# A change to a kernel

A Trainium2 kernel in Tile for eight cores. Each change is traced through the code before it is run; then its result is given, and at the end why.

## The inputs

From the reference program:

~~~python
D_MODEL = 2048
BATCH = 1
SEQ = 512
DEPTH = 1
N_META = 16
W_A = D_MODEL
H_A = 16
HD_A = W_A // H_A
CONV_A = 4
LRU_C = 8.0
W_B = D_MODEL
CONV_B = 31
EPS = 1e-6
SPLIT_SIZES = (W_A, W_A, W_B, W_B, W_B, D_MODEL, D_MODEL)
N_IN = sum(SPLIT_SIZES)
SPLIT_IDX = tuple(int(v) for v in np.cumsum(SPLIT_SIZES)[:-1])
kernel_name = "hybrid_rglru_conformer_conv_block"
_drawn_inputs = setup_float32
def setup_float32(seed: int = 0) -> dict:
    key = jax.random.key(0)
    ks = jax.random.split(key, 24)
    f32 = jnp.float32
    nrm = lambda k, shape, s: (jax.random.normal(k, shape, f32) * s).astype(f32)
    x = jax.random.normal(ks[0], (BATCH, SEQ, D_MODEL), f32)
    meta = nrm(ks[1], (N_META, D_MODEL), 1.0)
    norm_g = 1.0 + nrm(ks[2], (DEPTH, D_MODEL), 0.05)
    w_in = nrm(ks[3], (DEPTH, D_MODEL, N_IN), D_MODEL ** -0.5)
    conv_a_w = nrm(ks[4], (DEPTH, CONV_A, W_A), CONV_A ** -0.5)
    conv_a_b = nrm(ks[5], (DEPTH, W_A), 0.02)
    w_rg = nrm(ks[6], (DEPTH, H_A, HD_A, HD_A), HD_A ** -0.5)
    b_rg = nrm(ks[7], (DEPTH, W_A), 0.02)
    w_ig = nrm(ks[8], (DEPTH, H_A, HD_A, HD_A), HD_A ** -0.5)
    b_ig = nrm(ks[9], (DEPTH, W_A), 0.02)
    a_c = jax.random.uniform(ks[10], (DEPTH, W_A), f32, 0.9, 0.999)
    s = a_c ** (1.0 / LRU_C)
    lru_lambda = jnp.log(s) - jnp.log1p(-s)
    conv_b_w = nrm(ks[11], (DEPTH, CONV_B, W_B), CONV_B ** -0.5)
    conv_b_b = nrm(ks[12], (DEPTH, W_B), 0.02)
    ln_b_g = 1.0 + nrm(ks[13], (DEPTH, W_B), 0.05)
    ln_b_b = nrm(ks[14], (DEPTH, W_B), 0.02)
    w_proj_a = nrm(ks[15], (DEPTH, W_A, D_MODEL), W_A ** -0.5)
    w_proj_b = nrm(ks[16], (DEPTH, W_B, D_MODEL), W_B ** -0.5)
    w_out = nrm(ks[17], (DEPTH, D_MODEL, D_MODEL), D_MODEL ** -0.5)
    final_g = 1.0 + nrm(ks[18], (D_MODEL,), 0.05)
    return {"x": x, "meta": meta, "norm_g": norm_g, "w_in": w_in,
            "conv_a_w": conv_a_w, "conv_a_b": conv_a_b, "w_rg": w_rg, "b_rg": b_rg,
            "w_ig": w_ig, "b_ig": b_ig, "lru_lambda": lru_lambda,
            "conv_b_w": conv_b_w, "conv_b_b": conv_b_b, "ln_b_g": ln_b_g, "ln_b_b": ln_b_b,
            "w_proj_a": w_proj_a, "w_proj_b": w_proj_b, "w_out": w_out, "final_g": final_g}
def setup_float32(seed=0):
    import zlib
    import numpy as np
    out = dict(_drawn_inputs(seed))
    spreads = {}
    factors = {'norm_g': 2.763,
     'b_rg': 32.829,
     'b_ig': 26.697,
     'conv_b_b': 8.0,
     'ln_b_g': 4.932,
     'ln_b_b': 8.0}
    for name, (base, spread) in spreads.items():
        noise = np.random.default_rng([zlib.crc32(name.encode()), seed]).standard_normal(out[name].shape)
        drawn = base * np.exp(spread * noise) if base else spread * noise
        out[name] = __import__('jax').numpy.asarray(drawn.astype(out[name].dtype))
    for name, factor in factors.items():
        out[name] = (out[name] * factor).astype(out[name].dtype)
    return out
def setup_inputs():
    return {k: jnp.asarray(v).astype(jnp.bfloat16) for k, v in setup_float32(0).items()}
~~~

## The kernel

This version passes the check below.

~~~python
import concourse.bass as bass
from concourse import mybir
from concourse.masks import make_identity
BF = mybir.dt.bfloat16
F32 = mybir.dt.float32
ACTF = mybir.ActivationFunctionType
ALU = mybir.AluOpType
SH = ("core_a", "core_b", "hbm")
EPS = 1e-6
def input_shard_spec():
    last2 = (None, SH)
    last3 = (None, None, SH)
    return {
        "x": (None, SH, None), "meta": (SH, None),
        "conv_a_w": last3, "conv_a_b": last2, "b_rg": last2, "b_ig": last2,
        "lru_lambda": last2, "conv_b_w": last3, "conv_b_b": last2,
        "ln_b_g": last2, "ln_b_b": last2,
        "w_rg": (None, SH, None, None), "w_ig": (None, SH, None, None),
        "w_proj_a": last3, "w_proj_b": last3, "w_out": last3,
        "final_g": (SH,),
    }
def kernel(tc, ins, outs):
    nc = tc.nc
    E = mybir.EngineType
    out = outs[0][0]
    x = ins["x"][0]
    w_in = ins["w_in"][0].rearrange("(k p) n -> p k n", p=128)
    pid = nc.sync.partition_id()
    mult, add, sub, amax = ALU.mult, ALU.add, ALU.subtract, ALU.max
    V, A, T = nc.vector, nc.scalar, nc.tensor
    scr_p = nc.dram_tensor("scr_p", [256, 544], BF).ap()
    scr_x = nc.dram_tensor("scr_x", [8, 64, 256], BF).ap()
    a2a_x = nc.dram_tensor("a2a_x", [512, 256], BF).ap()
    scr_y = nc.dram_tensor("scr_y", [2, 128], F32).ap()
    I32 = mybir.dt.int32
    NR = 4
    ND = 31 - 4 * NR
    with tc.sbuf_pool(name="sb", bufs=1) as sb, tc.sbuf_pool(name="wp", bufs=5) as wp, \
            tc.sbuf_pool(name="tmp", bufs=2) as tmp, tc.sbuf_pool(name="slot", bufs=7) as slot, \
            tc.psum_pool(name="ps", bufs=8) as pp:
        def bank(shape, dt=F32):
            return pp.tile(shape, dt, name="b")
        def sl16(rows=128, cols=2048):
            return slot.tile([128, 2160], BF, name="s")[0:rows, 0:cols]
        def sl32(n):
            return slot.tile([128, 2160], BF, name="s")[:].bitcast(F32)[:, 0:2 * n].rearrange("p (i t) -> p i t", i=2)
        g_rstd = sb.tile([128, 8, 66], F32, name="g_rstd")
        KP = [(0, 2), (2, 4), (4, 8), (8, 12), (12, 16)]
        g_x = [sb.tile([128, 8, 66 * (b - a)], BF, name=f"g_x{a}") for a, b in KP]
        g_st = sb.tile([128, 8, 8], F32, name="g_st")
        g_ya = [sb.tile([128, 8, 512], BF, name=f"g_ya{c}") for c in range(2)]
        g_yb = [sb.tile([128, 8, 512], BF, name=f"g_yb{c}") for c in range(2)]
        g_m = [sb.tile([128, 8, 256], BF, name=f"g_m{c}") for c in range(3)]
        g_m3 = [sb.tile([128, 8, 128], BF, name=f"g_m3{i}") for i in range(2)]
        g_f = [sb.tile([128, 8, 129], F32, name=f"g_f{c}") for c in range(3)]
        g_f3 = [sb.tile([128, 8, 128], BF, name=f"g_f3{i}") for i in range(2)]
        g_s3 = sb.tile([128, 8, 2], F32, name="g_s3")
        dsts = [g_rstd, g_st, g_s3] + g_x + g_ya + g_yb + g_m + g_m3 + g_f + g_f3
        xown = sl16(66)
        gq = sb.tile([16, 128], BF, name="gq")
        prm = sb.tile([11 + ND, 256], BF, name="prm")
        wrg = sb.tile([128, 2, 128], BF, name="wrg")
        wig = sb.tile([128, 2, 128], BF, name="wig")
        fg = sb.tile([128, 256], BF, name="fg")
        def wpart(t, s, k0, k1):
            nc.sync.dma_start(out=t[:, k0:k1, :], in_=w_in[:, k0:k1, bass.ds(pid * 256 + 2048 * s, 256)])
        wt = {}
        def wnew(n):
            wt[n] = wp.tile([128, 16, 256], BF, name="w")
            return wt[n]
        def wproj(n, src):
            nc.sync.dma_start(out=wnew(n)[:], in_=ins[src][0].rearrange("(k p) n -> p k n", p=128))
        with tc.collective(replica_groups=[list(range(8))], shared_outs=[t[:] for t in dsts] + [a2a_x], sems=23) as cc, \
                tc.manual_schedule(engines={E.PE, E.DVE, E.Activation, E.Pool, E.SP}):
            nsem = [0]
            def gather(dst, src):
                i = nsem[0]
                nsem[0] += 1
                inc = cc.remote_dma_broadcast_einops(dst[:], src, remote_sem=cc.sems[i],
                                                     repeat="R p f -> S p R f")
                cc.wait_inc(cc.sems[i], inc, acquire=[dst[:]])
            nc.sync.dma_start(out=xown[0:64, 0:512], in_=x[:, 0:512])
            A.dma_start(out=gq[:], in_=ins["norm_g"][0].rearrange("(k p) -> k p", p=128))
            A.dma_start(out=xown[64:66, :], in_=ins["meta"][:, :])
            A.dma_start(out=xown[0:64, 512:2048], in_=x[:, 512:2048])
            vecs = ["conv_a_b", "b_rg", "b_ig", "lru_lambda", "conv_b_b", "ln_b_g", "ln_b_b"]
            def vec(eng, j):
                eng.dma_start(out=prm[4 + j:5 + j, :], in_=ins[vecs[j]][:, :])
            A.dma_start(out=prm[0:4, :], in_=ins["conv_a_w"][0])
            A.dma_start(out=prm[11:11 + ND, :], in_=ins["conv_b_w"][0, 4 * NR:31, :])
            w = wnew("gb")
            for q in range(2):
                wpart(w, 3, 4 * q, 4 * q + 4)
            wz = tmp.tile([128, 512], BF, name="zz")
            V.memset(wz[:], 0.0)
            ident = sb.tile([128, 128], BF, name="ident")
            make_identity(nc, ident[:])
            onesf = sb.tile([66, 128], F32, name="onesf")
            V.memset(onesf[:], 1.0)
            onec = sb.tile([128, 1], BF, name="onec")
            V.memset(onec[:], 1.0)
            epsc = sb.tile([128, 1], F32, name="epsc")
            V.memset(epsc[:], EPS)
            identf = sb.tile([66, 66], F32, name="identf")
            V.tensor_copy(identf[:], ident[0:66, 0:66])
            E4 = sb.tile([128, 32], BF, name="E4")
            for j in range(4):
                V.tensor_copy(E4[32 * j:32 * j + 32, :], ident[32 * j:32 * j + 32, 32 * j:32 * j + 32])
            A.preload_act_table(ACTF.Sqrt)
            p = sb.tile([128, 2, 544], BF, name="p")
            xaz = sb.tile([128, 2, 531], BF, name="xaz")
            nc.gpsimd.memset(p[:, :, 0:14], 0.0)
            nc.gpsimd.memset(p[:, :, 542:544], 0.0)
            nc.gpsimd.memset(xaz[:, :, 0:3], 0.0)
            for j in range(4):
                vec(nc.gpsimd, j)
            warm = bank([128, 512])
            for _ in range(7):
                T.matmul(warm[:], wz[:, 0:128], wz[:], start=True, stop=True)
            gT = sb.tile([128, 16], BF, name="gT")
            send = sl16(128, 1056).rearrange("p (k t) -> p k t", k=16)
            gps = bank([128, 16], BF)
            T.transpose(gps[:], gq[:], ident[0:16, 0:16])
            V.tensor_copy(gT[:], gps[:])
            for q, (k0, k1) in enumerate(KP):
                n = k1 - k0
                tp = bank([128, n, 66], BF)
                for d in range(n):
                    T.transpose(tp[:, d, :], xown[:, 128 * (k0 + d):128 * (k0 + d) + 128], ident[0:66, 0:66])
                V.tensor_tensor(send[:, k0:k1, :], tp[:],
                                gT[:, k0:k1].unsqueeze(2).broadcast_to([128, n, 66]), mult)
                gather(g_x[q], send[:, k0:k1, :].rearrange("p k t -> p (k t)"))
                if q in (1, 4):
                    nc.sync.dma_start(out=scr_y[0:1, 0:33].bitcast(BF), in_=send[0:1, k0, :])
                if q == 1:
                    wpart(w, 3, 8, 12)
                    wpart(w, 3, 12, 16)
            wpart(wnew("vb"), 2, 0, 8)
            wpart(wt["vb"], 2, 8, 16)
            for n, sx in (("xa", 0), ("sa", 1)):
                wpart(wnew(n), sx, 0, 16)
            for _ in range(11):
                T.matmul(warm[:, 0:256], wz[:, 0:128], wz[:, 0:256], start=True, stop=True)
            ss = sb.tile([66, 1], F32, name="ss")
            rs0 = sb.tile([66, 1], F32, name="rs0")
            rs1 = sb.tile([66, 1], F32, name="rs1")
            diag = sb.tile([66, 66], F32, name="diag")
            rown = sb.tile([128, 66], F32, name="rown")
            A.activation(sl16(66), xown, ACTF.Square, accum_out=ss[:])
            A.activation(rs0[:], ss[:], ACTF.Sqrt, bias=epsc[0:66, :], scale=1.0 / 2048)
            for j in range(4, 7):
                vec(A, j)
            V.reciprocal(rs1[:], rs0[:])
            V.tensor_scalar(diag[:], identf[:], rs1[:], None, mult)
            def gx(k):
                q = [j for j in range(5) if KP[j][0] <= k < KP[j][1]][0]
                return g_x[q], 66 * (k - KP[q][0])
            def hx(k, h):
                t, o = gx(k)
                return t[:, 4 * h:4 * h + 4, o:o + 66]
            def hfull(k):
                t, o = gx(k)
                return t[:, :, o:o + 64]
            pr = sb.tile([128, 2, 11 + ND], F32, name="pr")
            lam = pr[:, :, 7]
            sp4 = sb.tile([128, 2], F32, name="sp4")
            sp4n = sb.tile([128, 2], F32, name="sp4n")
            ab = sb.tile([128, 2], F32, name="ab")
            mx = sb.tile([128, 2], F32, name="mx")
            hb = sb.tile([128, 2, 2], F32, name="hb")
            def params():
                prps = bank([128, 2, 32], BF)
                for i in range(2):
                    T.transpose(prps[:, i, 0:11 + ND], prm[:, 128 * i:128 * i + 128], ident[0:11 + ND, 0:11 + ND])
                V.tensor_copy(pr[:], prps[:, :, 0:11 + ND])
                V.tensor_scalar(mx[:], lam, -1.0, 0.0, mult, amax)
                V.scalar_tensor_tensor(ab[:], lam, -1.0, lam, mult, amax)
                A.activation(ab[:], ab[:], ACTF.Exp, scale=-1.0)
                A.activation(ab[:], ab[:], ACTF.Ln, bias=1.0)
                V.tensor_tensor(sp4[:], ab[:], mx[:], add)
                V.tensor_scalar(sp4[:], sp4[:], 4.0, None, mult)
                V.tensor_scalar(sp4n[:], sp4[:], -1.0, None, mult)
                V.tensor_scalar(hb[:], pr[:, :, 5:7], 0.5, None, mult)
                V.tensor_scalar(pr[:, :, 11:11 + ND], pr[:, :, 11:11 + ND], 0.5, None, mult)
            gps4 = [[bank([128, 264]) for _ in range(2)] for _ in range(2)]
            for q, (k0, k1) in enumerate(KP):
                for i in range(2):
                    for h in range(2):
                        for k in range(k0, k1):
                            T.matmul(gps4[i][h][:], wt["gb"][:, k, 128 * i:128 * i + 128], hx(k, h),
                                     start=(k == 0), stop=(k == 15))
                if q == 3:
                    params()
                if q == 1:
                    rps = bank([128, 66])
                    T.matmul(rps[:], onesf[:], diag[:], start=True, stop=True)
                    V.tensor_copy(rown[:], rps[:])
                    gather(g_rstd, rown[:])
            nc.gpsimd.dma_start(out=wrg[:], in_=ins["w_rg"][0].rearrange("h i j -> i h j"))
            nc.gpsimd.dma_start(out=wig[:], in_=ins["w_ig"][0].rearrange("h i j -> i h j"))
            cw = sl16(8).rearrange("s (j n) -> s j n", j=4)[:, :, 0:256]
            V.memset(cw, 0.0)
            nc.gpsimd.dma_start(out=cw[0:7, :, :], in_=ins["conv_b_w"][0, 0:28, :].rearrange("(s j) n -> s j n", j=4))
            nc.gpsimd.dma_start(out=cw[7:8, 0:3, :], in_=ins["conv_b_w"][:, 28:31, :])
            nc.gpsimd.dma_start(out=fg[:], in_=ins["final_g"][:].partition_broadcast(128))
            cwq = sl16(8, 1024).rearrange("s (q j c) -> s q j c", q=8, j=4)
            nc.gpsimd.tensor_copy(cwq.rearrange("s q j c -> s j q c"), cw.rearrange("s j (q c) -> s j q c", c=32))
            def zfull(name, i):
                r = []
                for h in range(2):
                    ps = bank([128, 264])
                    for k in range(16):
                        T.matmul(ps[:], wt[name][:, k, 128 * i:128 * i + 128],
                                 hx(k, h), start=(k == 0), stop=(k == 15))
                    r.append(ps)
                return r
            def zmm(name, i, mid=None):
                ps = bank([128, 512])
                for k in range(16):
                    T.matmul(ps[:], wt[name][:, k, 128 * i:128 * i + 128],
                             hfull(k), start=(k == 0), stop=(k == 15))
                    if k == 7 and mid:
                        mid()
                return ps
            def evac(pss, dst):
                for h in range(2):
                    v = pss[h][:].rearrange("p (r t) -> p r t", r=4)
                    rs = g_rstd[:, 4 * h:4 * h + 4, :]
                    V.tensor_tensor(dst[:, 16 + 256 * h:272 + 256 * h].rearrange("p (r t) -> p r t", r=4),
                                    v[:, :, 0:64], rs[:, :, 0:64], mult)
                    V.tensor_tensor(dst[:, 8 * h:8 * h + 8].rearrange("p (r t) -> p r t", r=4),
                                    v[:, :, 64:66], rs[:, :, 64:66], mult)
            def evacp(pss, dst):
                for h in range(2):
                    V.tensor_tensor(dst[:, 264 * h:264 * h + 264], pss[h][:],
                                    g_rstd[:, 4 * h:4 * h + 4, :].rearrange("p r t -> p (r t)"), mult)
            def xmul(dst, ps):
                V.tensor_tensor(dst.rearrange("p (r t) -> p r t", r=8), ps[:].rearrange("p (r t) -> p r t", r=8),
                                g_rstd[:, :, 0:64], mult)
            tg = sl32(528)
            def gbpost(i):
                evacp(gps4[i], tg[:, i, :])
                A.activation(tg[:, i, :], tg[:, i, :], ACTF.Tanh, scale=0.5)
            gbpost(0)
            gbpost(1)
            vz = sl16(128, 1056).rearrange("p (i t) -> p i t", i=2)
            x4 = [None, None]
            def vbpost(vps, i):
                evacp(vps, vz[:, i, :])
                tv, vv = (t[:, i, :].rearrange("p (r t) -> p r t", r=8) for t in (tg, vz))
                V.scalar_tensor_tensor(p[:, i, 30:542].rearrange("p (r t) -> p r t", r=8), tv[:, :, 0:64], 1.0,
                                       vv[:, :, 0:64], add, mult)
                V.scalar_tensor_tensor(p[:, i, 14:30].rearrange("p (r t) -> p r t", r=8), tv[:, :, 64:66], 1.0,
                                       vv[:, :, 64:66], add, mult)
                nc.sync.dma_start(out=scr_p[128 * i:128 * i + 128, :], in_=p[:, i, :])
                x4[i] = sl16(128, 2160).rearrange("p (g t) -> p g t", g=4)
                for j in range(4):
                    nc.sync.dma_start(out=x4[i][32 * j:32 * j + 32, :, :],
                                in_=scr_p[128 * i:128 * i + 128, :].rearrange("(g c) t -> c g t", c=32)[:, :, j:j + 540])
            cacc = sb.tile([128, 2, 512], F32, name="cacc")
            def dtap(i, k):
                src = p[:, i, 4 * NR + k:4 * NR + k + 512]
                if k == 0:
                    A.activation(cacc[:, i, :], src, ACTF.Identity, bias=pr[:, i, 8:9], scale=pr[:, i, 11:12])
                else:
                    V.scalar_tensor_tensor(cacc[:, i, :], src, pr[:, i, 11 + k:12 + k], cacc[:, i, :], mult, add)
            vbpost(zfull("vb", 0), 0)
            dtap(0, 0)
            nc.sync.dma_start(out=scr_x.rearrange("s t f -> t s f"), in_=x.rearrange("t (s f) -> t s f", s=8))
            vps1 = zfull("vb", 1)
            early = min(5, ND)
            for k in range(1, early):
                dtap(0, k)
            wtps = bank([128, 8, 8], BF)
            for q in range(8):
                T.transpose(wtps[:, q, :], cwq[:, q, :, :].rearrange("s j c -> s (j c)"), ident[0:8, 0:8])
            wtab = sb.tile([128, 8 * NR], BF, name="wtab")
            lhsW = sb.tile([128, 8 * NR, 32], BF, name="lhsW")
            vbpost(vps1, 1)
            dtap(1, 0)
            V.tensor_scalar(wtab[:].rearrange("p (q s) -> p q s", q=8), wtps[:, :, 0:NR], 0.5, None, mult)
            nc.gpsimd.tensor_tensor(lhsW[:], E4[:].unsqueeze(1).broadcast_to([128, 8 * NR, 32]),
                                    wtab[:].unsqueeze(2).broadcast_to([128, 8 * NR, 32]), mult)
            for n, sx in (("sb", 4), ("ma", 5), ("mb", 6)):
                wpart(wnew(n), sx, 0, 16)
            yc = sb.tile([128, 2, 512], BF, name="yc")
            ysq = sb.tile([128, 2, 512], BF, name="ysq")
            order = []
            late = [(0, k) for k in range(early, ND)]
            for k in range(1, ND):
                order.append((1, k))
                if late:
                    order.append(late.pop(0))
            def dtaps(n):
                for _ in range(min(n, len(order))):
                    dtap(*order.pop(0))
            xc = sb.tile([128, 2, 528], BF, name="xc")
            accs = sl32(528)
            prod = sl32(528)
            def conva(xps, i):
                evac(xps, xaz[:, i, 3:531])
                A.activation(accs[:, i, :], xaz[:, i, 0:528], ACTF.Identity, bias=pr[:, i, 4:5], scale=pr[:, i, 0:1])
                for k in range(1, 4):
                    A.activation(prod[:, k % 2, :], xaz[:, i, k:k + 528], ACTF.Copy, scale=pr[:, i, k:k + 1])
                    nc.gpsimd.tensor_tensor(xc[:, i, :] if k == 3 else accs[:, i, :], accs[:, i, :],
                                            prod[:, k % 2, :], add)
            xps0 = zfull("xa", 0)
            dtaps(2)
            conva(xps0, 0)
            dtaps(7)
            conva(zfull("xa", 1), 1)
            dtaps(8)
            i = nsem[0]
            nsem[0] += 1
            inc = cc.remote_dma_broadcast_einops(a2a_x.flatten(), scr_x.flatten(), remote_sem=cc.sems[i],
                                                 rearrange="R (S c) -> S (R c)")
            cc.wait_inc(cc.sems[i], inc, acquire=[a2a_x])
            tr = sl32(528)
            ti = sl32(528)
            aa = sl32(528)
            wproj("pa", "w_proj_a")
            xres = sb.tile([128, 4, 256], BF, name="xres")
            cps = [bank([128, 512]) for _ in range(2)]
            for i in range(2):
                for s in range(NR):
                    for g in range(4):
                        q = 4 * i + g
                        T.matmul(cps[i][32 * g:32 * g + 32, :], lhsW[:, NR * q + s, :],
                                 x4[i][:, g, 4 * s:4 * s + 512], start=(s == 0), stop=(s == NR - 1),
                                 tile_position=(0, 32 * g))
            a2 = sl32(528)
            th = tr
            def gate_pre(ps):
                zz = tmp.tile([128, 512], BF, name="zz")
                t1 = tmp.tile([128, 512], F32, name="t1")
                xmul(zz[:], ps)
                A.activation(t1[:], zz[:], ACTF.Tanh, scale=0.5)
                return zz, t1
            def gate_post(r, i, zt):
                V.scalar_tensor_tensor(r[:, i, :], zt[1][:], 1.0, zt[0][:], add, mult)
            sa2 = sb.tile([128, 2, 512], BF, name="sa2")
            sb2 = sb.tile([128, 2, 512], BF, name="sb2")
            sa0 = zmm("sa", 0)
            for i in range(2):
                for (wg, dst, bi) in ((wrg, tr, 0), (wig, ti, 1)):
                    for h in range(2):
                        ps = bank([128, 264])
                        T.matmul(ps[:], wg[:, i, :], xc[:, i, 264 * h:264 * h + 264], start=True, stop=True)
                        A.activation(dst[:, i, 264 * h:264 * h + 264], ps[:], ACTF.Tanh,
                                     bias=hb[:, i, bi:bi + 1], scale=0.5)
            def lru1(i):
                A.activation(aa[:, i, :], tr[:, i, :], ACTF.Exp, bias=sp4n[:, i:i + 1], scale=sp4n[:, i:i + 1])
                A.activation(th[:, i, :], tr[:, i, :], ACTF.Tanh, bias=sp4[:, i:i + 1], scale=sp4[:, i:i + 1])
                A.activation(a2[:, i, :], aa[:, i, :], ACTF.Square)
                A.activation(th[:, i, :], th[:, i, :], ACTF.Relu)
                A.activation(a2[:, i, :], a2[:, i, :], ACTF.Identity, bias=1.0)
                A.activation(ti[:, i, :], ti[:, i, :], ACTF.Identity, bias=1.0)
                nc.gpsimd.tensor_tensor(a2[:, i, :], a2[:, i, :], th[:, i, :], mult)
                nc.gpsimd.tensor_tensor(ti[:, i, :], ti[:, i, :], xc[:, i, :], mult)
            zsa = [gate_pre(sa0)]
            dtaps(8)
            lru1(0)
            zsa.append(gate_pre(zmm("sa", 1)))
            wproj("pb", "w_proj_b")
            nc.sync.dma_start(out=xres[:], in_=a2a_x.rearrange("(c t) e -> t c e", t=128))
            lru1(1)
            for i in range(2):
                while any(t[0] == i for t in order):
                    dtaps(1)
                V.tensor_tensor(yc[:, i, :], cps[i][:], cacc[:, i, :], add)
                A.activation(ysq[:, i, :], yc[:, i, :], ACTF.Square)
            st = sb.tile([128, 8], F32, name="st")
            sps = bank([128, 4, 2])
            def lnstats():
                for c in range(4):
                    for j, src in enumerate((yc, ysq)):
                        for i in range(2):
                            T.matmul(sps[:, c, j:j + 1], src[:, i, 128 * c:128 * c + 128], onec[:],
                                     start=(i == 0), stop=(i == 1))
            sb0ps = zmm("sb", 0)
            sb1ps = zmm("sb", 1, lnstats)
            V.tensor_copy(st[:], sps[:].rearrange("p c j -> p (c j)"))
            gather(g_st, st[:])
            for i in range(2):
                gate_post(sa2, i, zsa[i])
            for i in range(2):
                A.activation(a2[:, i, :], a2[:, i, :], ACTF.Sqrt)
            A.preload_act_table(ACTF.Tanh)
            zsb = [gate_pre(sb0ps), gate_pre(sb1ps)]
            hh = sl32(528)
            for i in range(2):
                nc.gpsimd.tensor_tensor(ti[:, i, :], ti[:, i, :], a2[:, i, :], mult)
            sst = sb.tile([128, 8], F32, name="sst")
            mv = sb.tile([128, 4, 2], F32, name="mv")
            var = sb.tile([128, 4], F32, name="var")
            t4 = sb.tile([128, 4], F32, name="t4")
            rsm = sb.tile([128, 8], F32, name="rsm")
            rhi = sb.tile([128, 8], BF, name="rhi")
            rlo = sb.tile([128, 8], BF, name="rlo")
            V.tensor_reduce(sst[:], g_st[:].rearrange("p r f -> p f r"), mybir.AxisListType.X, add)
            V.tensor_scalar(mv[:].rearrange("p c j -> p (c j)"), sst[:], 1.0 / 2048, None, mult)
            mean, ex2 = mv[:, :, 0], mv[:, :, 1]
            V.tensor_tensor(var[:], mean, mean, mult)
            V.tensor_tensor(var[:], ex2, var[:], sub)
            V.tensor_scalar(var[:], var[:], 0.0, EPS, amax, add)
            y = rsm[:, 0:4]
            V.tensor_scalar(t4[:].bitcast(I32), var[:].bitcast(I32), 1, None, ALU.logical_shift_right)
            V.tensor_scalar(y.bitcast(I32), t4[:].bitcast(I32), -1, 0x5F3759DF, mult, add)
            for _ in range(2):
                V.scalar_tensor_tensor(t4[:], y, -0.5, y, mult, mult)
                V.tensor_tensor(t4[:], t4[:], var[:], mult)
                V.scalar_tensor_tensor(y, t4[:], 1.5, y, add, mult)
            V.tensor_tensor(rsm[:, 4:8], mean, y, mult)
            V.tensor_copy(rhi[:], rsm[:])
            V.tensor_tensor(rlo[:], rsm[:], rhi[:], sub)
            ya = sb.tile([128, 2, 2, 256], BF, name="ya")
            def yout(h):
                sl = slice(256 * h, 256 * h + 256)
                V.scalar_tensor_tensor(ya[:, h, :, :], hh[:, :, 16 + 256 * h:272 + 256 * h], 0.25,
                                       sa2[:, :, sl], mult, mult)
                gather(g_ya[h], ya[:, h, :, :].rearrange("p i t -> p (i t)"))
            for i in range(2):
                V.tensor_tensor_scan(hh[:, i, :], aa[:, i, :], ti[:, i, :], 0.0, mult, add)
            yout(0)
            rb = [bank([128, 512]) for _ in range(2)]
            def rbcast():
                for j in range(2):
                    for c in range(4):
                        for n, r in enumerate((rhi, rlo)):
                            T.matmul(rb[j][:, 128 * c:128 * c + 128],
                                     r[:, 4 * j + c:4 * j + c + 1].broadcast_to([128, 128]), ident[:],
                                     start=(n == 0), stop=(n == 1))
            tma = sl32(512)
            tmb = sl32(512)
            def mgate(t, i, ps):
                xmul(t[:, i, :], ps)
                A.activation(t[:, i, :], t[:, i, :], ACTF.Tanh, scale=0.5)
            ma0 = zmm("ma", 0)
            rbcast()
            ma1 = zmm("ma", 1)
            yb = sb.tile([128, 2, 2, 256], BF, name="yb")
            def lnout(h, between=None):
                v = tmp.tile([128, 2, 256], F32, name="v")
                tv = tmp.tile([128, 512], F32, name="t1")[:].rearrange("p (i t) -> p i t", i=2)
                sl = slice(256 * h, 256 * h + 256)
                V.tensor_tensor(v[:], yc[:, :, sl], rb[0][:, sl].unsqueeze(1).broadcast_to([128, 2, 256]), mult)
                V.tensor_tensor(v[:], v[:], rb[1][:, sl].unsqueeze(1).broadcast_to([128, 2, 256]), sub)
                if between:
                    between()
                for i in range(2):
                    A.activation(v[:, i, :], v[:, i, :], ACTF.Identity, bias=pr[:, i, 10:11], scale=pr[:, i, 9:10])
                A.activation(tv, v[:], ACTF.Tanh, scale=0.5)
                V.scalar_tensor_tensor(v[:], tv, 1.0, v[:], add, mult)
                V.scalar_tensor_tensor(yb[:, h, :, :], v[:], 0.25, sb2[:, :, sl], mult, mult)
                gather(g_yb[h], yb[:, h, :, :].rearrange("p i t -> p (i t)"))
            def silu_sb():
                for i in range(2):
                    gate_post(sb2, i, zsb[i])
            wproj("wo", "w_out")
            lnout(0, silu_sb)
            mgate(tma, 0, ma0)
            mgate(tma, 1, ma1)
            yout(1)
            mb0 = zmm("mb", 0)
            lnout(1)
            mgate(tmb, 0, mb0)
            mgate(tmb, 1, zmm("mb", 1))
            A.preload_act_table(ACTF.Sqrt)
            m1 = sl32(512)
            def PY(n, c, i):
                g = (g_ya, g_yb)[n == "pb"]
                hs = slice(128 * (c % 2), 128 * (c % 2) + 128)
                gy = g[c // 2][:].rearrange("p r (i t) -> p (r i) t", i=2)
                il = (0, 1) if i is None else (i,)
                ps = bank([128, len(il), 128])
                for j, ii in enumerate(il):
                    for k in range(16):
                        T.matmul(ps[:, j, :], wt[n][:, k, 128 * ii:128 * ii + 128], gy[:, k, hs],
                                 start=(k == 0), stop=(k == 15))
                return ps, slice(il[0], il[-1] + 1), slice(128 * c, 128 * c + 128)
            def PA(c):
                ps, il, sl = PY("pa", c, None)
                V.scalar_tensor_tensor(m1[:, il, sl], tma[:, il, sl], 1.0, ps[:], add, mult)
            def PB(c, i, dst):
                ps, il, sl = PY("pb", c, i)
                mm = tmp.tile([128, 2, 128], BF, name="mm")
                V.scalar_tensor_tensor(tmb[:, il, sl], tmb[:, il, sl], 1.0, ps[:], add, mult)
                V.tensor_tensor(mm[:, il, :], m1[:, il, sl], tmb[:, il, sl], add)
                gather(dst, mm[:, il, :].rearrange("p i t -> p (i t)"))
            def W(c):
                gm = g_m[c][:].rearrange("p r (i t) -> p (r i) t", i=2)
                ps = bank([128, 256])
                for k in range(16):
                    T.matmul(ps[:], gm[:, k, :], wt["wo"][:, k, :], start=(k == 0), stop=(k == 15))
                h = tmp.tile([128, 256], F32, name="h")
                V.scalar_tensor_tensor(h[:], ps[:], 0.5, xres[:, c, :], mult, add)
                pk = tmp.tile([128, 129], F32, name="pk")
                V.tensor_tensor(pk[:, 0:128].bitcast(BF), h[:], fg[:], mult)
                jk = tmp.tile([128, 256], BF, name="jk")
                A.activation(jk[:], h[:], ACTF.Square, accum_out=pk[:, 128:129])
                gather(g_f[c], pk[:])
            def F(c):
                fs = tmp.tile([128, 1], F32, name="fs")
                V.tensor_reduce(fs[:], g_f[c][:, :, 128:129].rearrange("p r o -> p (r o)"),
                                mybir.AxisListType.X, add)
                A.activation(fs[:], fs[:], ACTF.Sqrt, bias=epsc[:], scale=1.0 / 2048)
                V.reciprocal(fs[:], fs[:])
                o = sl16().rearrange("p (r f) -> p r f", r=8)
                for q in range(2):
                    rs = slice(4 * q, 4 * q + 4)
                    V.tensor_scalar(o[:, rs, :], g_f[c][:, rs, 0:128].bitcast(BF), fs[:], None, mult)
                    nc.sync.dma_start(out=out[128 * c:128 * c + 128, 1024 * q:1024 * q + 1024],
                                      in_=o[:, rs, :].rearrange("p r f -> p (r f)"))
            def W3():
                ss3 = tmp.tile([128, 2], F32, name="ss3")
                hs = tmp.tile([128, 256], F32, name="h")
                pk = tmp.tile([128, 2, 128], BF, name="pk3")
                jk = tmp.tile([128, 256], BF, name="jk")
                for e in range(2):
                    cs = slice(128 * e, 128 * e + 128)
                    ps = bank([128, 128])
                    for i in range(2):
                        for r in range(8):
                            T.matmul(ps[:], g_m3[i][:, r, :], wt["wo"][:, 2 * r + i, cs],
                                     start=(i == 0 and r == 0), stop=(i == 1 and r == 7))
                    V.scalar_tensor_tensor(hs[:, cs], ps[:], 0.5, xres[:, 3, cs], mult, add)
                    A.activation(jk[:, cs], hs[:, cs], ACTF.Square, accum_out=ss3[:, e:e + 1])
                    V.tensor_tensor(pk[:, e, :], hs[:, cs], fg[:, cs], mult)
                    if e == 1:
                        gather(g_s3, ss3[:])
                    gather(g_f3[e], pk[:, e, :])
            def F3():
                fs = tmp.tile([128, 1], F32, name="fs")
                V.tensor_reduce(fs[:], g_s3[:].rearrange("p r o -> p (r o)"), mybir.AxisListType.X, add)
                A.activation(fs[:], fs[:], ACTF.Sqrt, bias=epsc[:], scale=1.0 / 2048)
                V.reciprocal(fs[:], fs[:])
                o = sl16().rearrange("p (r e f) -> p r e f", r=8, e=2)
                V.tensor_scalar(o[:, :, 0, :], g_f3[0][:], fs[:], None, mult)
                for q, eng in ((0, nc.sync), (1, A)):
                    rs = slice(4 * q, 4 * q + 4)
                    V.tensor_scalar(o[:, rs, 1, :], g_f3[1][:, rs, :], fs[:], None, mult)
                    eng.dma_start(out=out[384:512, 1024 * q:1024 * q + 1024], in_=o[:, rs, :, :].rearrange("p r e f -> p (r e f)"))
            PA(0)
            PB(0, None, g_m[0])
            PA(1)
            PB(1, None, g_m[1])
            W(0)
            PA(2)
            F(0)
            W(1)
            PB(2, None, g_m[2])
            F(1)
            PA(3)
            for i in range(2):
                PB(3, i, g_m3[i])
            W(2)
            W3()
            F(2)
            F3()
~~~

## The check

Each version is built for the chip and then run in the instruction-level simulator with its race detector on. The run must end, and the outputs must be finite and agree with the reference within bounds. A version can fail by a data race, a semaphore race, a deadlock, NaN or inf, wrong values, a read of memory that it has not written, or a refusal by the build. The simulator fills memory that was never written with NaN and refuses most reads of bytes that still belong to an earlier tile. Tile gives a tile its slot at its first write; tiles of one tag take their slots in the order in which the code first writes them, while other ready work may be reordered; a deadlock over slots is found when the kernel is built.

## Change 1, to the kernel above

~~~diff
--- before.py
+++ after.py
@@ -168,6 +168,7 @@
             ab = sb.tile([128, 2], F32, name="ab")
             mx = sb.tile([128, 2], F32, name="mx")
             hb = sb.tile([128, 2, 2], F32, name="hb")
+            lnh = sb.tile([128, 2, 2], F32, name="lnh")
             def params():
                 prps = bank([128, 2, 32], BF)
                 for i in range(2):
@@ -181,6 +182,7 @@
                 V.tensor_scalar(sp4[:], sp4[:], 4.0, None, mult)
                 V.tensor_scalar(sp4n[:], sp4[:], -1.0, None, mult)
                 V.tensor_scalar(hb[:], pr[:, :, 5:7], 0.5, None, mult)
+                V.tensor_scalar(lnh[:], pr[:, :, 9:11], 0.5, None, mult)
                 V.tensor_scalar(pr[:, :, 11:11 + ND], pr[:, :, 11:11 + ND], 0.5, None, mult)
             gps4 = [[bank([128, 264]) for _ in range(2)] for _ in range(2)]
             for q, (k0, k1) in enumerate(KP):
@@ -271,16 +273,10 @@
             early = min(5, ND)
             for k in range(1, early):
                 dtap(0, k)
-            wtps = bank([128, 8, 8], BF)
-            for q in range(8):
-                T.transpose(wtps[:, q, :], cwq[:, q, :, :].rearrange("s j c -> s (j c)"), ident[0:8, 0:8])
             wtab = sb.tile([128, 8 * NR], BF, name="wtab")
             lhsW = sb.tile([128, 8 * NR, 32], BF, name="lhsW")
             vbpost(vps1, 1)
             dtap(1, 0)
-            V.tensor_scalar(wtab[:].rearrange("p (q s) -> p q s", q=8), wtps[:, :, 0:NR], 0.5, None, mult)
-            nc.gpsimd.tensor_tensor(lhsW[:], E4[:].unsqueeze(1).broadcast_to([128, 8 * NR, 32]),
-                                    wtab[:].unsqueeze(2).broadcast_to([128, 8 * NR, 32]), mult)
             for n, sx in (("sb", 4), ("ma", 5), ("mb", 6)):
                 wpart(wnew(n), sx, 0, 16)
             yc = sb.tile([128, 2, 512], BF, name="yc")
@@ -305,6 +301,12 @@
                     nc.gpsimd.tensor_tensor(xc[:, i, :] if k == 3 else accs[:, i, :], accs[:, i, :],
                                             prod[:, k % 2, :], add)
             xps0 = zfull("xa", 0)
+            wtps = bank([128, 8, 8], BF)
+            for q in range(8):
+                T.transpose(wtps[:, q, :], cwq[:, q, :, :].rearrange("s j c -> s (j c)"), ident[0:8, 0:8])
+            V.tensor_scalar(wtab[:].rearrange("p (q s) -> p q s", q=8), wtps[:, :, 0:NR], 0.5, None, mult)
+            nc.gpsimd.tensor_tensor(lhsW[:], E4[:].unsqueeze(1).broadcast_to([128, 8 * NR, 32]),
+                                    wtab[:].unsqueeze(2).broadcast_to([128, 8 * NR, 32]), mult)
             dtaps(2)
             conva(xps0, 0)
             dtaps(7)
@@ -341,13 +343,14 @@
             sa2 = sb.tile([128, 2, 512], BF, name="sa2")
             sb2 = sb.tile([128, 2, 512], BF, name="sb2")
             sa0 = zmm("sa", 0)
-            for i in range(2):
+            def gates(i):
                 for (wg, dst, bi) in ((wrg, tr, 0), (wig, ti, 1)):
                     for h in range(2):
                         ps = bank([128, 264])
                         T.matmul(ps[:], wg[:, i, :], xc[:, i, 264 * h:264 * h + 264], start=True, stop=True)
                         A.activation(dst[:, i, 264 * h:264 * h + 264], ps[:], ACTF.Tanh,
                                      bias=hb[:, i, bi:bi + 1], scale=0.5)
+            gates(0)
             def lru1(i):
                 A.activation(aa[:, i, :], tr[:, i, :], ACTF.Exp, bias=sp4n[:, i:i + 1], scale=sp4n[:, i:i + 1])
                 A.activation(th[:, i, :], tr[:, i, :], ACTF.Tanh, bias=sp4[:, i:i + 1], scale=sp4[:, i:i + 1])
@@ -360,7 +363,8 @@
             zsa = [gate_pre(sa0)]
             dtaps(8)
             lru1(0)
-            zsa.append(gate_pre(zmm("sa", 1)))
+            sa1 = zmm("sa", 1, lambda: gates(1))
+            zsa.append(gate_pre(sa1))
             wproj("pb", "w_proj_b")
             nc.sync.dma_start(out=xres[:], in_=a2a_x.rearrange("(c t) e -> t c e", t=128))
             lru1(1)
@@ -378,6 +382,7 @@
                             T.matmul(sps[:, c, j:j + 1], src[:, i, 128 * c:128 * c + 128], onec[:],
                                      start=(i == 0), stop=(i == 1))
             sb0ps = zmm("sb", 0)
+            zsb = [gate_pre(sb0ps)]
             sb1ps = zmm("sb", 1, lnstats)
             V.tensor_copy(st[:], sps[:].rearrange("p c j -> p (c j)"))
             gather(g_st, st[:])
@@ -386,7 +391,6 @@
             for i in range(2):
                 A.activation(a2[:, i, :], a2[:, i, :], ACTF.Sqrt)
             A.preload_act_table(ACTF.Tanh)
-            zsb = [gate_pre(sb0ps), gate_pre(sb1ps)]
             hh = sl32(528)
             for i in range(2):
                 nc.gpsimd.tensor_tensor(ti[:, i, :], ti[:, i, :], a2[:, i, :], mult)
@@ -422,6 +426,7 @@
             for i in range(2):
                 V.tensor_tensor_scan(hh[:, i, :], aa[:, i, :], ti[:, i, :], 0.0, mult, add)
             yout(0)
+            zsb.append(gate_pre(sb1ps))
             rb = [bank([128, 512]) for _ in range(2)]
             def rbcast():
                 for j in range(2):
@@ -443,13 +448,14 @@
                 v = tmp.tile([128, 2, 256], F32, name="v")
                 tv = tmp.tile([128, 512], F32, name="t1")[:].rearrange("p (i t) -> p i t", i=2)
                 sl = slice(256 * h, 256 * h + 256)
-                V.tensor_tensor(v[:], yc[:, :, sl], rb[0][:, sl].unsqueeze(1).broadcast_to([128, 2, 256]), mult)
-                V.tensor_tensor(v[:], v[:], rb[1][:, sl].unsqueeze(1).broadcast_to([128, 2, 256]), sub)
+                for i in range(2):
+                    V.tensor_tensor(v[:, i, :], yc[:, i, sl], rb[0][:, sl], mult)
+                for i in range(2):
+                    V.tensor_tensor(v[:, i, :], v[:, i, :], rb[1][:, sl], sub)
+                    A.activation(tv[:, i, :], v[:, i, :], ACTF.Tanh, bias=lnh[:, i, 1:2], scale=lnh[:, i, 0:1])
+                    A.activation(v[:, i, :], v[:, i, :], ACTF.Identity, bias=pr[:, i, 10:11], scale=pr[:, i, 9:10])
                 if between:
                     between()
-                for i in range(2):
-                    A.activation(v[:, i, :], v[:, i, :], ACTF.Identity, bias=pr[:, i, 10:11], scale=pr[:, i, 9:10])
-                A.activation(tv, v[:], ACTF.Tanh, scale=0.5)
                 V.scalar_tensor_tensor(v[:], tv, 1.0, v[:], add, mult)
                 V.scalar_tensor_tensor(yb[:, h, :, :], v[:], 0.25, sb2[:, :, sl], mult, mult)
                 gather(g_yb[h], yb[:, h, :, :].rearrange("p i t -> p (i t)"))
@@ -499,16 +505,22 @@
                 jk = tmp.tile([128, 256], BF, name="jk")
                 A.activation(jk[:], h[:], ACTF.Square, accum_out=pk[:, 128:129])
                 gather(g_f[c], pk[:])
-            def F(c):
+            def scale_of(src):
                 fs = tmp.tile([128, 1], F32, name="fs")
-                V.tensor_reduce(fs[:], g_f[c][:, :, 128:129].rearrange("p r o -> p (r o)"),
-                                mybir.AxisListType.X, add)
+                V.tensor_reduce(fs[:], src.rearrange("p r o -> p (r o)"), mybir.AxisListType.X, add)
                 A.activation(fs[:], fs[:], ACTF.Sqrt, bias=epsc[:], scale=1.0 / 2048)
                 V.reciprocal(fs[:], fs[:])
+                return fs
+            def F(c):
+                fs = scale_of(g_f[c][:, :, 128:129])
                 o = sl16().rearrange("p (r f) -> p r f", r=8)
                 for q in range(2):
                     rs = slice(4 * q, 4 * q + 4)
-                    V.tensor_scalar(o[:, rs, :], g_f[c][:, rs, 0:128].bitcast(BF), fs[:], None, mult)
+                    if c == 2 and q == 1:
+                        for r in range(4, 8):
+                            A.activation(o[:, r, :], g_f[c][:, r, 0:128].bitcast(BF), ACTF.Copy, scale=fs[:])
+                    else:
+                        V.tensor_scalar(o[:, rs, :], g_f[c][:, rs, 0:128].bitcast(BF), fs[:], None, mult)
                     nc.sync.dma_start(out=out[128 * c:128 * c + 128, 1024 * q:1024 * q + 1024],
                                       in_=o[:, rs, :].rearrange("p r f -> p (r f)"))
             def W3():
@@ -530,15 +542,12 @@
                         gather(g_s3, ss3[:])
                     gather(g_f3[e], pk[:, e, :])
             def F3():
-                fs = tmp.tile([128, 1], F32, name="fs")
-                V.tensor_reduce(fs[:], g_s3[:].rearrange("p r o -> p (r o)"), mybir.AxisListType.X, add)
-                A.activation(fs[:], fs[:], ACTF.Sqrt, bias=epsc[:], scale=1.0 / 2048)
-                V.reciprocal(fs[:], fs[:])
+                fs = scale_of(g_s3[:])
                 o = sl16().rearrange("p (r e f) -> p r e f", r=8, e=2)
-                V.tensor_scalar(o[:, :, 0, :], g_f3[0][:], fs[:], None, mult)
                 for q, eng in ((0, nc.sync), (1, A)):
                     rs = slice(4 * q, 4 * q + 4)
-                    V.tensor_scalar(o[:, rs, 1, :], g_f3[1][:, rs, :], fs[:], None, mult)
+                    for e in range(2):
+                        V.tensor_scalar(o[:, rs, e, :], g_f3[e][:, rs, :], fs[:], None, mult)
                     eng.dma_start(out=out[384:512, 1024 * q:1024 * q + 1024], in_=o[:, rs, :, :].rearrange("p r e f -> p (r e f)"))
             PA(0)
             PB(0, None, g_m[0])
~~~

### Trace

1. The diff, hunk by hunk.
 - `lnh`: a new [128,2,2] F32 tile in `sb`, 16 bytes a partition, written in `params()` from `pr[:, :, 9:11]`.
 - `wtps`, the eight transposes, `wtab` and `lhsW` move from before `vbpost(vps1, 1)` to after `zfull("xa", 0)`. Touched: one PSUM bank, the life of `cwq` (tag "s"), PE, DVE and Pool order.
 - The gate loop becomes `gates(i)`. `gates(0)` stays in place and `gates(1)` runs as `mid` of `zmm("sa", 1, ...)`. Touched: four "b" banks, `tr[:, 1]`, `ti[:, 1]`.
 - `gate_pre(sb0ps)` moves ahead of `zmm("sb", 1, lnstats)`, and `gate_pre(sb1ps)` moves behind `yout(0)`. Touched: tags "zz" and "t1" of `tmp` (bufs=2).
 - `lnout`: operations split per `i`, Tanh taken from `lnh`, `between()` placed after the activations.
 - `scale_of` factors the final scale. `F(2)` puts four copies on ScalarE. `F3` loops over `e` inside `q`.

2. `lnh`. `vecs` places `ln_b_g` at row 4+5=9 of `prm` and `ln_b_b` at row 10, so `lnh[:, i, 0]` is half the gain and `lnh[:, i, 1]` half the bias. The writer is `V.tensor_scalar(lnh[:], pr[:, :, 9:11], 0.5, None, mult)`, after `V.tensor_copy(pr[:], ...)` and long before `lnout`. The later halving covers only columns `11:11 + ND`. Tanh(0.5·g·v + 0.5·b) equals the old Tanh(0.5·(g·v + b)). Closed by that line.

3. `wtps`. Is anything read before it is written? `lhsW` is first read by the `cps` matmuls, which come after `conva(zfull("xa", 1), 1)`; the Pool write of `lhsW` stands before `conva(xps0, 0)`. The transposes read `cwq`, written by the Pool copy before `zfull` is even defined. Closed for data.

4. Could the longer life of `cwq` starve tag "s", with 7 slots? At the move the live tiles are at most `cwq`, `tg`, `vz`, `x4[0]` and `x4[1]`, five of them; `xown`, `send`, the Square scratch and `cw` have had their last accesses written earlier. `accs` and `prod` make seven, and their first writes come after the transposes that free `cwq`. `tr` and `ti` come later still, once `tg` and `vz` are done. No cycle.

5. Banks around `gates(1)`. `cps[0]` and `cps[1]` stay live until `V.tensor_tensor(yc[:, i, :], cps[i][:], ...)`. That leaves six: `sa0`, four for `gates(0)`, one for `sa1`. The four of `gates(1)` need earlier banks back. `sa0` is freed by the DVE `xmul` in `gate_pre(sa0)`, and the `gates(0)` banks by ScalarE Tanh calls; all of these precede the wait on `sa1` on their engines and depend only on instructions written earlier. Could the open `sa1` group lose its bits after `k == 7`? The PSUM page of the Trainium skill says `first_mm` clears only the bank that holds the output, and the gate outputs are other live tiles, hence other banks. `gates(1)` writes `tr[:, 1]` and `ti[:, 1]` before `lru1(1)` reads them, while `lru1(0)` touches only index 0. Closed.

6. The `gate_pre(sb0ps)` move. The lines are
 `zz = tmp.tile([128, 512], BF, name="zz")`, `t1 = tmp.tile([128, 512], F32, name="t1")`, `xmul(zz[:], ps)` on DVE, then Tanh into `t1` on ScalarE. The pool is `tc.sbuf_pool(name="tmp", bufs=2)`. The readers that end these tiles are in `gate_post`: `V.scalar_tensor_tensor(r[:, i, :], zt[1][:], 1.0, zt[0][:], add, mult)`, on DVE.
 Tiles of "zz" by first write: `wz`, done after its last warm-up matmul; `zsa[0]`; `zsa[1]`; `zsb[0]`; `zsb[1]`. When `zsa[0]` and `zsa[1]` have been written, both slots are taken. For "t1" the first two are likewise `zsa[0]` and `zsa[1]`.

7. Is a slot back before `zsb[0]` is written? The changed order on DVE is:
 - `xmul` of `zsa[1]` (second "zz" slot taken);
 - the remaining `dtaps` and the two `yc` additions;
 - `xmul` of `zsb[0]`, the first write of the next "zz" tile;
 - `V.tensor_copy(st[:], ...)`;
 - `gate_post(sa2, 0, zsa[0])`, then `gate_post(sa2, 1, zsa[1])`.
 The `xmul` of `zsb[0]` needs a slot whose tile has had its last read. The last read of `zsa[0]` is in `gate_post(sa2, 0, ...)`, further down the same engine's order. No other line reads or retires either tile earlier.

8. Could DVE take `gate_post` first, since its inputs are ready? The body is under `tc.manual_schedule(engines={E.PE, E.DVE, E.Activation, E.Pool, E.SP})`, which names DVE. Its body is not printed, but its name and the layout of the code agree with written order per engine: `mid` is threaded through `zmm`, `between` through `lnout`, and `wproj("pb", ...)` stands exactly behind the last use of `wt["sa"]`. In the version before, `zsb = [gate_pre(sb0ps), gate_pre(sb1ps)]` stood behind both `gate_post(sa2, ...)` calls, so the two slots were returned first. With written order, `xmul` waits for a release that only a later DVE instruction gives: a cycle inside one engine. The suspicion stands. Only a scheduler that still lifts ready work past a blocked instruction on DVE would escape it.

9. `zsb[1]` after `yout(0)`. By then `gate_post(sa2, ...)` would have freed the slots, and `zsb[0]` takes just one, so this move has no cycle of its own. `sb1ps` keeps one bank longer, with `cps` and `sps` finished by then; `rb` (two), `ma0` and `ma1` fit.

10. `lnout`. `tv` (tag "t1") is now written by ScalarE before `between()`, while `zsb[0]` and `zsb[1]` hold both "t1" slots until `silu_sb`. Does that close another cycle? ScalarE's Tanh waits for `gate_post(sb2, 0, ...)` on DVE. DVE reaches it after two products and two subtractions, none of which needs that Tanh, since `V.tensor_tensor(v[:, i, :], v[:, i, :], rb[1][:, sl], sub)` touches the other half of `v`. The Tanh of `zsb[1]` stands earlier on ScalarE. No cycle. In each half the Tanh reads `v[:, i, :]` before Identity overwrites it, both written in that order, and the final product reads both results.

11. The tail. `scale_of(g_f[c][:, :, 128:129])` and `scale_of(g_s3[:])` are three-dimensional, as the rearrange expects. In `F(2)`, r = 4 to 7 write `o[:, r, :]`, [128,256], from 128 F32 words seen as 256 bf16; `fs` is a [128,1] scale, which the ScalarE page of the Trainium skill allows as a per-partition pointer operand. `F3` fills both `e` halves of `rs` before each store. All closed.

12. Weighing. Everything but the early `gate_pre(sb0ps)` closes. That call asks for a third tile of "zz" while both slots wait on a DVE instruction written later, so with DVE in written order the cycle occurs on every run and is found at build. What remains open is the unseen body of `manual_schedule`. The forecast is a deadlock over the slots of "zz".

Verdict before the run: it deadlocks (chance of passing: 9 in 100).

### Result

The version deadlocked.

~~~text
concourse.bass_interp.DeadlockException: Deadlock detected!
Tile zz_765 (needed by I-767, InstTensorTensor from kernel.py::240) is waiting for a slot of tag 'zz' (without tag= or offset=, a tile's tag is its name) of pool 'tmp' (bufs=2); all of that tag's slots are held by zz_679, zz_727.
If the tiles on a line above must be live at the same time, raise bufs= for their tag or give some of them another tag.
Core 0, ins I-768, InstActivation from kernel.py::339 deadlocked waiting for instruction I-767, InstTensorTensor from kernel.py::240 to complete in instruction I-768
Core 0, ins I-802, InstTensorCopy from kernel.py::387 deadlocked waiting for instruction I-767, InstTensorTensor from kernel.py::240 to start in instruction I-802
Core 0, ins I-803, InstRemoteDMABroadcastHostgenTriggerAnt from kernel.py::79 deadlocked waiting for instruction I-802, InstTensorCopy from kernel.py::387 to complete in instruction I-803
Core 0, ins I-804, InstRemoteWaitInc from kernel.py::81 deadlocked waiting for instruction I-803, InstRemoteDMABroadcastHostgenTriggerAnt from kernel.py::79 to complete in instruction I-804
Core 0, ins I-805, InstTensorScalarPtr from kernel.py::342 deadlocked waiting for instruction I-802, InstTensorCopy from kernel.py::387 to start in instruction I-805
Core 0, ins I-806, InstTensorScalarPtr from kernel.py::342 deadlocked waiting for instruction I-805, InstTensorScalarPtr from kernel.py::342 to start in instruction I-806
Core 0, ins I-807, InstActivation from kernel.py::392 deadlocked waiting for instruction I-768, InstActivation from kernel.py::339 to start in instruction I-807
Core 0, ins I-808, InstActivation from kernel.py::392 deadlocked waiting for instruction I-807, InstActivation from kernel.py::392 to start in instruction I-808
Core 0, ins I-809, InstLoadActFuncSet from kernel.py::393 deadlocked waiting for instruction I-808, InstActivation from kernel.py::392 to start in instruction I-809
Core 0, ins I-811, InstTensorTensor from concourse/k
~~~

## Trying a fix

Step 7 found it: `zz_765` is `zsb[0]`, first written by I-767 (`xmul`, line 240); `zz_679` and `zz_727` are `zsa[0]` and `zsa[1]`. I-805 and I-806 (line 342, `gate_post`) would free them but queue behind I-767. Both must precede the early `gate_pre(sb0ps)`.

~~~diff
--- before.py
+++ after.py
@@ -383,10 +383,10 @@
                                      start=(i == 0), stop=(i == 1))
             sb0ps = zmm("sb", 0)
+            for i in range(2):
+                gate_post(sa2, i, zsa[i])
             zsb = [gate_pre(sb0ps)]
             sb1ps = zmm("sb", 1, lnstats)
             V.tensor_copy(st[:], sps[:].rearrange("p c j -> p (c j)"))
             gather(g_st, st[:])
-            for i in range(2):
-                gate_post(sa2, i, zsa[i])
             for i in range(2):
                 A.activation(a2[:, i, :], a2[:, i, :], ACTF.Sqrt)
~~~

Both `gate_post(sa2, ...)` calls need only the Tanh results of `zsa`, written earlier on ScalarE, so both slots of "zz" and "t1" return before `zsb[0]`. The remaining risk is `tv` in `lnout(0)`: ScalarE's Tanh waits for a "t1" slot that `silu_sb` frees on DVE afterwards. DVE reaches that call through the other half of `v` without needing the blocked Tanh, so no cycle shows. A pass is likely. Chance of passing: 85 in 100.

The patched version passed the check.

The patched version passed, so the order of the `zsa` releases was the fault and, as forecast, `tv` in `lnout(0)` closes no cycle; it was not run on a chip. The patch cures it and keeps the early `gate_pre(sb0ps)`; both `gate_post` calls now precede the `st` copy. "Both must precede" is false: one frees a slot. "need only the Tanh results" is false: `gate_post` also reads `zt[0]`, from `xmul`.

## Why change 1 failed

The deciding rule is that a tile waits for a free slot of its tag, while under a `tc.manual_schedule` that names its engine each instruction waits for the one before it on that engine to start. It comes from the message together with `bufs=2`.

Before the change, `zsb = [gate_pre(sb0ps), gate_pre(sb1ps)]` stood behind the `gate_post(sa2, i, zsa[i])` loop. Both slots were therefore released earlier in DVE's written order than the `xmul` that asked for one.

On a chip. The build stops while the instructions are being ordered, so no program exists and nothing reaches a chip.

The trace in hindsight. The forecast before the run was right. Steps 6 and 7 decided it.

Step 5 holds: the `xmul` of `sa0` and the four `gates(0)` Tanh calls stand before the wait on `sa1` on their engines, and they free banks that `gates(1)` takes. Step 10 also holds: the patched version passed with `tv` written before `between()`.

Step 7 is false in two details, neither of which touches the cycle. No `dtaps` remain between the `xmul` of `zsa[1]` and that of `zsb[0]`: `order` has 14 + 10 = 24 entries, and the calls for 2, 7, 8 and 8 written earlier use them all. And the Tanh in `gate_pre` does read each "zz" tile earlier; only the last read is in `gate_post`.

Step 1 is inexact on `wtab` and `lhsW`: only the transposes into `wtps` stood before `vbpost(vps1, 1)`, while the writes of `wtab` and `lhsW` stood after it and after `dtap(1, 0)`.

Step 8 rested on the unseen body of `manual_schedule`. The message settles that doubt, since DVE instructions wait there for their predecessors "to start".

To carry over. When a call that takes a rotating tile is moved earlier under a manual schedule, count the tag's live tiles at its new place and if no slot is free there, check that some slot's release neither stands later on the engine of the waiting write nor depends on that write through another engine.
